# A change to a kernel

A Trainium2 kernel in raw Bass. Each change is traced through the code before it is run; then its result is given, and at the end why.

## The inputs

From the reference program:

~~~python
D_MODEL = 2048
BATCH = 1
SEQ = 512
DEPTH = 1
CHUNK = 64
N_MIXERS = 2
EPS = 1e-6
SSM_EXPAND = 2
D_INNER = SSM_EXPAND * D_MODEL
SSM_HEADDIM = 64
SSM_HEADS = D_INNER // SSM_HEADDIM
SSM_GROUPS = 8
SSM_HEADS_PER_GROUP = SSM_HEADS // SSM_GROUPS
SSM_STATE = 128
SSM_CONV = 4
SSD_CHUNK = CHUNK
CONV_DIM = D_INNER + 2 * SSM_GROUPS * SSM_STATE
SSM_IN = D_INNER + CONV_DIM + SSM_HEADS
DT_MIN = 1e-3
DT_MAX = 1e-1
POOL_EXPAND = 2
D_POOL = POOL_EXPAND * D_MODEL
POOL_WINDOWS = (2, 4, 8, 16)
POOL_GROUPS = len(POOL_WINDOWS)
POOL_GROUP_DIM = D_POOL // POOL_GROUPS
D_MIX = D_MODEL
D_RNN = D_MIX // 2
RNN_BLOCKS = 16
RNN_BLOCK = D_RNN // RNN_BLOCKS
CONV_WIDTH = 4
LRU_C = 8.0
MLA_HEADS = 8
QK_NOPE = 128
QK_ROPE = 64
V_HEAD = 128
D_ATT = MLA_HEADS * V_HEAD
Q_LORA = 512
KV_LORA = 512
ROPE_THETA = 10000.0
Q_BLOCK = 128
IN_SPLITS = (D_RNN, D_RNN, Q_LORA, KV_LORA, QK_ROPE, D_ATT)
D_IN = D_RNN + D_RNN + Q_LORA + KV_LORA + QK_ROPE + D_ATT
ADA_SCALE = 0.5
def setup_inputs(seed=0):
    out = dict(first_inputs(seed))
    for name, value in second_inputs(seed + 1).items():
        if name != "x":
            out[name + "_2"] = value
    return out
def setup_inputs(seed=0):
    import zlib
    import numpy as np
    out = dict(_drawn_inputs(seed))
    spreads = {}
    factors = {'ssm_conv_b': 5.634,
     'b_ada_2': 5.668,
     'conv_b_2': 8.0,
     'b_rg_a_2': 200.0,
     'b_rg_x_2': 64.0,
     'q_a_norm_2': 8.0,
     'w_uq_2': 3.723,
     'kv_a_norm_2': 8.0,
     'q_norm_nope_2': 8.0,
     'q_norm_rope_2': 8.0,
     'k_norm_nope_2': 8.0,
     'k_norm_rope_2': 8.0,
     'w_rg_a_2': 2.772}
    for name, (base, spread) in spreads.items():
        noise = np.random.default_rng([zlib.crc32(name.encode()), seed]).standard_normal(out[name].shape)
        drawn = base * np.exp(spread * noise) if base else spread * noise
        out[name] = __import__('jax').numpy.asarray(drawn.astype(out[name].dtype))
    for name, factor in factors.items():
        out[name] = (out[name] * factor).astype(out[name].dtype)
    return out
~~~

## The kernel

This version passes the check below. Parts that the changes do not touch are left out, as marked.

~~~python
from contextlib import ExitStack
import numpy as np
import concourse.bass as bass
from concourse import mybir
F32 = mybir.dt.float32
F32R = mybir.dt.float32r
I32 = mybir.dt.int32
ALU = mybir.AluOpType
ACT = mybir.ActivationFunctionType
AX_X = mybir.AxisListType.X
P = 128
SEQ = 512
NT = SEQ // P
D = 2048
KB = D // P
EPS = 1e-6
D_INNER = 4096
GROUPS = 8
HPG = 8
HD = 64
HEADS = GROUPS * HPG
STATE = 128
TAPS = 4
CONV_DIM = D_INNER + 2 * GROUPS * STATE
CONV_BLOCKS = CONV_DIM // P
# ... lines 26 to 28 left out
RING = 4
UKT = 4
UCOL = 256
UNIT = UKT * UCOL
# ... lines 33 to 39 stand in the diff
ROW_LN, ROW_QA, ROW_KVA = 96, 112, 116
ROW_NORM = 224
ROW_CONV_B = 256
ROW_SHIFT_B, ROW_SCALE_B = 304, 320
ROW_CONV2_W, ROW_CONV2_B, ROW_LRU = 336, 368, 376
ROW_RG_A, ROW_RG_X, ROW_C = 384, 392, 400
# ... lines 46 to 56 left out
TKT, TCOL = 2, 512
OUT1_UPP = D_INNER // P // TKT
Y_HALF = D_INNER // P // 2
# ... lines 60 to 74 stand in the diff
    return L_OUT1 + (unit - U_OUT1) // RING + (unit > U_OUT1)
LRU_STEPS = 18
PAIR_STEPS = 21
# ... lines 78 to 83 stand in the diff
        self.eng, self.sem, self.n, self.base = eng, sem, 0, 0
    def done(self, instruction):
        instruction.then_inc(self.sem, 1)
        self.n += 1
    def wait(self, behind=0):
        self.eng.wait_ge(self.sem, self.base + (self.n - behind))
# ... lines 90 to 98 left out
def build_program(nc, x, ln_g, final_g, ssm_w_in, ssm_conv_w, ssm_conv_b, ssm_dt_bias, ssm_a_log, ssm_d,
# ... lines 100 to 103 left out
    with ctx:
        sem_names = {}
        def sem(name):
            assert name not in sem_names
            sem_names[name] = ctx.enter_context(nc.semaphore(name))
            return sem_names[name]
        def sb(name, shape, dt=F32, scope=ctx):
            return scope.enter_context(nc.sbuf_tensor(name, shape, dt))
        cs_rows = nc.dram_tensor("cs_rows", (HEADS, SEQ), F32).ap()
# ... lines 113 to 115 left out
        ps = ctx.enter_context(nc.psum_tensor("ps", [P, 8, 512], F32))
        w_raw = sb("w_raw", [P, RING, UNIT])
        w_hi = sb("w_hi", [P, RING, UNIT], F32R)
        w_lo = sb("w_lo", [P, RING, UNIT], F32R)
        ident = sb("ident", [P, P])
        ones = sb("ones", [P, P])
        cols = sb("cols", [P, 4 * P])
# ... lines 123 to 133 left out
        hn_hi = sb("hn_hi", [P, KB, SEQ], F32R, scope1)
        hn_lo = sb("hn_lo", [P, KB, SEQ], F32R, scope1)
        xraw = sb("xraw", [P, 6, 3 + SEQ], F32, scope1)
        tri = sb("tri", [P, P], F32, scope1)
        halves = sb("halves", [2, P], F32, scope1)
        d2 = sb("d_pairs", [2, HEADS // 2], F32, scope1)
        dcol = sb("dcol", [P, HEADS // 2], F32, scope1)
        convc = sb("convc", [P, TAPS + 1, CONV_BLOCKS], F32, scope1)
        prep = sb("prep", [P, 3 * NT, HEADS], F32, scope1)
        silu_c = sb("silu_c", [P, KB], F32, scope1)
        th_c = sb("th_c", [P, KB], F32, scope1)
        scope_x = ExitStack()
        xt = sb("xt", [P, NT, D], F32, scope_x)
        xjunk = sb("xjunk", [P, D], F32, scope_x)
        vrows = sb("vrows", [P, 4, P], F32, scope_x)
        xss = sb("xss", [P, NT], F32, scope_x)
        xrs = sb("xrs", [P, NT], F32, scope_x)
# ... lines 151 to 157 stand in the diff
        xst = sb("xst", [P, GB, SEQ], F32, scope_g)
        th = sb("th", [P, 2, 2, SEQ], F32, scope_g)
# ... lines 160 to 181 left out
        y_parts = [[sb(f"y_{what}{i}", [P, Y_HALF, SEQ], F32R, scope_o) for what in ("hi", "lo")]
                   for i in range(1)]
        y_in = sb("y_in", [P, 2, 2, SEQ], F32, scope_o)
        y_parts += [[sb(f"y_{what}{i}", [P, Y_HALF, SEQ], F32R, scope_o) for what in ("hi", "lo")]
                    for i in range(1, 2)]
# ... lines 187 to 248 left out
        consts_made = sem("consts_made")
        rows_zeroed = sem("rows_zeroed")
        small_landed = sem("small_landed")
        x_landed = [sem(f"x_landed{t}") for t in range(NT)]
        xss_ready = sem("xss_ready")
        x_std_ready = sem("x_std_ready")
        x_normed = sem("x_normed")
        cols_turned = sem("cols_turned")
        cols_ready = sem("cols_ready")
        c_tanh_ready = sem("c_tanh_ready")
        x_turned = sem("x_turned")
        hn_hi_ready = sem("hn_hi_ready")
        hn_lo_ready = sem("hn_lo_ready")
        raw_landed = [sem(f"raw_landed{s}") for s in range(RING)]
        hi_ready = sem("hi_ready")
        lo_ready = sem("lo_ready")
# ... lines 265 to 274 stand in the diff
        cs_turned = sem("cs_turned")
# ... lines 276 to 282 stand in the diff
        z_tanh_ready = sem("z_tanh_ready")
# ... lines 284 to 302 left out
        ada_used = sem("ada_used")
# ... lines 304 to 396 left out
        x1_tok = x1_rows.rearrange("(t p) n -> p t n", p=P)
# ... lines 398 to 404 stand in the diff
        def walk(eng, body, steps=None, per=0):
            body(0, False, True)
            with eng.Fori(1, GROUPS) as g:
# ... lines 408 to 410 left out
            if steps:
                steps.leave(GROUPS - 1, per)
# ... lines 413 to 418 stand in the diff
                n = ap.shape[0]
                sp.dma_start(vrows[r:r + n, t, :], ap).then_inc(small_landed, 16)
# ... lines 421 to 428 stand in the diff
            rows(ROW_CONV_B, ssm_conv_b[0].rearrange("(b c) -> b c", c=P))
            rows(ROW_SHIFT_B, b_ada_2[0, 0:2 * D].rearrange("(b c) -> b c", c=P))
            rows(ROW_CONV2_W, conv_w_2[0].rearrange("k (b c) -> (k b) c", c=P))
            rows(ROW_CONV2_B, conv_b_2[0].rearrange("(b c) -> b c", c=P))
            rows(ROW_LRU, lru_lambda_2[0].rearrange("(b c) -> b c", c=P))
# ... lines 434 to 446 stand in the diff
                for u in range(GU):
                    p, kq = divmod(u, UPP)
# ... lines 449 to 452 left out
                    if p == 0:
                        loads = [(dst[:, :, h * P:(h + 1) * P], src,
                                  g * P + 2 * D_INNER + h * GROUPS * P, P) for h in range(2)]
                    elif p == 3:
                        loads = [(dst[:, k:k + 2, :], src[:, k:k + 2, :], g * GB * P, UCOL) for k in (2, 0)]
# ... lines 458 to 468 stand in the diff
                        used = sp.snap(g * KB + k - 1) if prev else k - 1
# ... lines 470 to 475 left out
            def load(unit, slot, view, src):
                sp.wait_ge(lo_ready, unit)
                sp.dma_start(view, src).then_inc(raw_landed[slot], 16)
# ... lines 479 to 481 left out
            def out1_units(i, us):
                fixed = isinstance(i, int)
                at = i * TCOL if fixed else sp.snap(i * TCOL)
                for u in us:
                    if fixed and u < RING:
                        sp.wait_ge(lo_ready, U_OUT1 + u - RING + 1)
                        for k in range(TKT):
                            sp.dma_start(tok_view(w_raw, u)[:, k, :], w_rows[:, u * TKT + k, 0:TCOL]
                                         ).then_inc(raw_landed[u], 16)
# ... lines 491 to 499 left out
            def load_x1(i):
                fixed = isinstance(i, int)
                at = i * TCOL if fixed else sp.snap(i * TCOL)
                n = i * 16 + 16
                sp.wait_ge(x1_free, n if fixed else sp.snap(n))
# ... lines 505 to 513 left out
            for j in range(Y_HALF // 2, Y_HALF):
                if j == Y_LAST:
                    sp.wait_ge(y_stored, GROUPS * 16)
# ... lines 517 to 519 left out
            sp.wait_ge(yt_free, GROUPS + 1)
            sp.sem_inc(x1_free, 16)
            sp.dma_start(gateb[:], final_g.partition_broadcast(P)).then_inc(gateb_landed, 16)
# ... lines 523 to 535 left out
            sp.wait_ge(unit_used, U_RNN - OUT1_UPP // 2)
# ... lines 537 to 540 left out
            sp.wait_ge(unit_used, U_RNN - 2)
            sp.wait_ge(ada_stored, 16 * GROUPS)
# ... lines 543 to 545 left out
            sp.dma_start(rt_i[:], positions_2[0].rearrange("(t p) -> p t", p=P),
                         allow_slow_non_contiguous=True).then_inc(rope_in_landed, 16)
            sp.dma_start(invf[:], inv_freq.partition_broadcast(P)).then_inc(rope_in_landed, 16)
            sp.wait_ge(x1g_ready, NT * OUT_PANELS)
            sp.dma_start(gateb[:], b_ada_2[0, 2 * D:].partition_broadcast(P)).then_inc(gateb_landed, 16)
            with sp.Fori(1, RNN_PANELS) as i:
                load_panel(i, i * UPP + U_RNN, i * UCOL)
            with sp.Fori(0, QKV_PANELS) as i:
# ... lines 554 to 560 stand in the diff
            ukv_rows = w_ukv_2[0].rearrange("(k p) n -> p k n", p=P)
            with sp.Fori(0, PAIRS) as i:
                for u in range(4):
                    cols_, rows_ = (2 * QH, uq_rows) if u < 2 else (TCOL, ukv_rows)
# ... lines 565 to 569 left out
            def out2_units(i, us):
                fixed = isinstance(i, int)
# ... lines 572 to 576 left out
            def out2_rest(i):
                fixed = isinstance(i, int)
# ... lines 579 to 581 left out
                sp.dma_start(xo[:], x1_tok[:, :, bass.ds(at, TCOL)]).then_inc(xo_landed, 16)
                out2_units(i, range(RING, OUT2_UPP))
            out2_units(0, range(RING))
            sp.wait_ge(unit_used, U_OUT2)
# ... lines 586 to 592 left out
        def _(pool):
            st = Steps(pool, pool_step)
            nc.gpsimd.memset(vrows[:], 0.0).then_inc(rows_zeroed, 1)
# ... lines 596 to 605 left out
            st.done(nc.gpsimd.affine_select(out=halves[:], in_=halves[:], compare_op=ALU.is_ge, fill=0.0,
                                            base=HD - 1, pattern=[[-1, P]], channel_multiplier=HD))
            st.wait()
# ... lines 609 to 617 stand in the diff
                pool.dma_start(csb[:, c % 2, :, :], src.partition_broadcast(P)).then_inc(csb_landed[c % 2], 16)
# ... lines 619 to 621 left out
            def body(g, prev, cur):
# ... lines 623 to 631 left out
                if cur:
                    pool.wait_ge(ada_used, g * KB + KB)
# ... lines 634 to 652 left out
            pool.wait_ge(h_lo_ready, KB)
# ... lines 654 to 664 left out
            pool.wait_ge(unit_used, U_PAIR)
# ... lines 666 to 677 left out
            with pool.Fori(0, PAIRS) as g:
# ... lines 679 to 695 left out
                nc.gpsimd.tensor_tensor(qpe[:, :, :, 0:ROPE // 2], rt[0][:], rt[1][:], ALU.subtract)
                nc.gpsimd.tensor_tensor(qpe[:, :, :, ROPE // 2:], rt[2][:], rt[3][:], ALU.add
                                        ).then_inc(rope_turned, 1)
# ... lines 699 to 745 stand in the diff
                nc.scalar.activation(xraw[:, 2 * j:2 * j + 2, 3:], ps[:, b:b + 2, :], ACT.Copy
# ... lines 747 to 754 left out
                nc.scalar.activation(th[:, j % 2, :, :], src, ACT.Tanh).then_inc(conv_tanh_ready, 1)
# ... lines 756 to 767 stand in the diff
            def chunk_exps(gp, c):
                act.wait_ge(wa_ready, gp * NQ + c + 1)
                nc.scalar.activation(we[:], wa[:], ACT.Exp).then_inc(we_ready, 1)
                act.wait_ge(seg_ready, gp * NQ + c + 1)
                nc.scalar.activation(seg[:], seg[:], ACT.Exp).then_inc(decay_ready, 1)
            def body(g, prev, cur):
                gp = g - 1
# ... lines 775 to 783 stand in the diff
                    if prev and u in (3, 6, 9, 12):
# ... lines 785 to 795 left out
            def split_hi(unit, slot, landed):
                act.wait_ge(raw_landed[slot], landed * 16)
                act.wait_ge(unit_used, unit - RING + 1)
                nc.scalar.activation(w_hi[:, slot, :], w_raw[:, slot, :], ACT.Copy).then_inc(hi_ready, 1)
# ... lines 800 to 802 left out
            def y_hi(j):
                for b in (2 * j, 2 * j + 1):
                    if b % 2 == 0:
                        act.wait_ge(y_in_landed[j % 2], 16 * (j // 2 + 1))
                    if b == 0:
# ... lines 808 to 815 stand in the diff
                if j == Y_HALF // 2 + 1:
                    act.wait_ge(gated, GROUPS)
                    nc.scalar.activation(gz[:], yt[:], ACT.Square).then_inc(y_squared, 1)
                if j == Y_LAST - 1:
                    act.wait_ge(yt_free, GROUPS + 1)
# ... lines 821 to 823 left out
            nc.scalar.activation(yrs, yrs, ACT.Sqrt).then_inc(ysq_std_ready, 1)
            def x1_squares(i):
# ... lines 826 to 834 left out
                act.dma_start(x1_tok[:, :, bass.ds(i * TCOL, TCOL)], x1p[:]).then_inc(x1_free, 16)
# ... lines 836 to 847 left out
            for n, r in ((1, x1rs), (2, x1rr)):
                act.wait_ge(x1_mean_ready, n)
                nc.scalar.activation(r, r, ACT.Sqrt).then_inc(x1_std_ready, 1)
# ... lines 851 to 917 left out
            def pair(g, prev, cur):
                gp = g - 1
                for k in range(8):
# ... lines 921 to 949 left out
                    if cur and k == 5:
                        act.wait_ge(nrm_ready, g + 1)
                        nc.scalar.activation(nrm[:], nrm[:], ACT.Sqrt).then_inc(nrm_std_ready, 1)
                if cur:
                    act.wait_ge(pair_turned, g + 1)
                    nc.scalar.activation(qt[:], ps[:, 0:2, :], ACT.Copy, scale=gain_c[:, 0:1])
                    nc.scalar.activation(kt[:], ps[:, 2:4, :], ACT.Copy, scale=gain_c[:, 1:2]).then_inc(qk_ready, 1)
                    act.wait_ge(pe_turned, g + 2)
                    nc.scalar.activation(qpt[:], ps[:, 4, :], ACT.Copy).then_inc(qk_ready, 1)
# ... lines 959 to 963 left out
            act.wait_ge(unit_used, U_OUT2)
            for b in range(KB):
                src = xr[:, b, :] if b < 8 else ga[:, b - 8, :]
                nc.scalar.activation(y2_hi[:, b, :], src, ACT.Copy).then_inc(y2_hi_ready, 1)
            def out2_panel(i, last):
# ... lines 969 to 972 left out
                if last:
                    for t in range(NT):
                        act.wait_ge(o_ready, i + t + 1)
                        act.dma_start(out_tok[:, t, i * TCOL:(i + 1) * TCOL], oo[:, t, :]).then_inc(out_stored, 16)
                    return
                act.wait_ge(o_ready, i + 1)
                act.dma_start(out_tok[:, :, bass.ds(i * TCOL, TCOL)], oo[:]).then_inc(out_stored, 16)
# ... lines 980 to 982 left out
            act.wait_ge(out_stored, 16 * (OUT_PANELS + NT))
# ... lines 984 to 1036 stand in the diff
                st.wait()
                st.done(nc.vector.tensor_tensor(s1[:], s1[:], e[:], ALU.mult))
# ... lines 1039 to 1055 left out
            def take_cs():
                dve.wait_ge(cs_summed, 1)
                nc.vector.tensor_copy(prep[:, NT:2 * NT, :], ps[:, 4, 0:NT * HEADS].rearrange(
# ... lines 1059 to 1065 stand in the diff
                st.done(nc.vector.tensor_copy(gd[:], dcol[:, bass.ds(gp * GB, GB)]))
            def conv_constants(g):
                st.done(nc.vector.tensor_copy(gconv[:, :, 0:2], convc[:, :, D_INNER // P:].rearrange(
                    "p k (j g) -> p k j g", g=GROUPS)[:, :, :, bass.ds(g, 1)].rearrange("p k j g -> p k (j g)")))
                st.done(nc.vector.tensor_copy(gconv[:, :, 2:6], convc[:, :, bass.ds(g * GB, GB)]))
            def ada_rows(g, k):
                dve.wait_ge(ada_landed[k % 2], (g * (KB // 2) + k // 2 + 1) * 16)
# ... lines 1073 to 1078 left out
                dve.wait_ge(ada_used, g * KB + k)
# ... lines 1080 to 1170 left out
            def body(g, prev, cur):
                gp = g - 1
                if prev:
                    group_constants(gp)
                    st.wait()
# ... lines 1176 to 1186 stand in the diff
                    if prev and u == 0:
                        z_silu(gp, 1)
                        if not cur:
                            dve.wait_ge(z_acc_freed, 3 * GROUPS)
# ... lines 1191 to 1216 left out
            def split_lo(unit, slot):
                dve.wait_ge(hi_ready, unit + 1)
                nc.vector.tensor_tensor(w_lo[:, slot, :], w_raw[:, slot, :], w_hi[:, slot, :].bitcast(F32),
                                        ALU.subtract).then_inc(lo_ready, 1)
            def out1_lo(i, u):
                split_lo(i * OUT1_UPP + (U_OUT1 + u), u % RING)
            def y_lo(j):
                for b in (2 * j, 2 * j + 1):
                    dve.wait_ge(y_hi_ready, b + 1)
                    nc.vector.scalar_tensor_tensor(y_block(b, 1), y_in[:, j % 2, b % 2, :],
                                                   cols[:, ROW_NORM + b:ROW_NORM + b + 1],
                                                   y_block(b, 0).bitcast(F32), ALU.mult, ALU.subtract
# ... lines 1229 to 1236 stand in the diff
                    dve.wait_ge(yt_ready, GROUPS * NQ)
                    nc.vector.tensor_tensor(yt[:], yt[:], gz[:], ALU.mult).then_inc(gated, 1)
                if j == Y_HALF // 2 + 2:
                    dve.wait_ge(yt_free, GROUPS)
# ... lines 1241 to 1249 left out
            mean_eps(yrs, ps[:, 4, 0:NT], D_INNER, 4 * EPS).then_inc(ysq_mean_ready, 1)
# ... lines 1251 to 1253 left out
            def x1_panel(i):
                dve.wait_ge(x_in_landed, i * 16 + 16)
                for t in range(NT):
                    if t < NT - 1:
                        dve.wait_ge(d_bank_done, i * (NT - 1) + t + 1)
                    else:
                        dve.wait_ge(unit_used, i * OUT1_UPP + (U_OUT1 + OUT1_UPP))
# ... lines 1261 to 1589 left out
            dve.wait_ge(y2_lo_ready, KB)
            dve.sem_inc(out_stored, 16)
            def out2_panel(i, last):
                for u in range(OUT2_UPP):
                    if u == OUT2_UPP - 1:
                        dve.wait_ge(xo_landed, i * 16 + 16)
                        dve.wait_ge(out_stored, i * 16 + 16)
                        for t in range(NT):
                            if t < NT - 1:
                                dve.wait_ge(z_bank_done, i * (NT - 1) + t + 1)
                            else:
                                dve.wait_ge(unit_used, i * OUT2_UPP + (U_OUT2 + OUT2_UPP))
# ... lines 1602 to 1615 left out
            out2_panel(OUT_PANELS - 1, True)
# ... lines 1617 to 1656 stand in the diff
                    mm = nc.tensor.matmul(ps[:, 4, t * HEADS:(t + 1) * HEADS], tri[:], dtv[5][:, t, :],
# ... lines 1658 to 1664 left out
            def project(g, u):
                p, kq = divmod(u, UPP)
                s = u % RING
                if kq == 0:
                    if p == 0:
                        if not isinstance(g, int) or g:
# ... lines 1671 to 1677 stand in the diff
                    for k in range(UKT):
                        kb = kq * UKT + k
                        w = [unit_ap(r, s)[:, k, n * P:(n + 1) * P] for r in (w_hi, w_lo)]
# ... lines 1681 to 1684 left out
                mm.then_inc(unit_used, 1)
# ... lines 1686 to 1715 left out
            def body(g, prev, cur):
                gp = g - 1
# ... lines 1718 to 1726 stand in the diff
                    if prev and u in (3, 6, 9, 12):
# ... lines 1728 to 1732 left out
            def tok_unit(unit_wait, slot, n, lhs, kb0, first, last, freed=None, done=None):
                pe.wait_ge(lo_ready, unit_wait)
# ... lines 1735 to 1744 left out
                mm.then_inc(unit_used, 1)
# ... lines 1746 to 1787 left out
            def panels(part, unit, count, lru=None):
                with pe.Fori(0, count) as i:
                    for u in range(UPP):
                        pe.wait_ge(lo_ready, i * UPP + (unit + u + 1))
                        if part == 0:
                            pe.wait_ge(h_lo_ready, (u + 1) * UKT)
# ... lines 1794 to 1803 left out
                        mm.then_inc(unit_used, 1)
# ... lines 1805 to 1813 left out
            panels(1, U_RNN + 16, 4)
# ... lines 1815 to 1821 stand in the diff
                    w = [unit_ap(r, u, ROPE)[:, k, :] for r in (w_hi, w_lo)]
                    mm = three(ps[0:ROPE, 0, :], *w, h_hi[:, kb, :], h_lo[:, kb, :], kb == 0, kb == KB - 1)
                mm.then_inc(unit_used, 1)
# ... lines 1825 to 1948 left out
~~~

## The check

Each version is built for the chip and then run in the instruction-level simulator with its race detector on. The run must end, and the outputs must be finite and agree with the reference within bounds. A version can fail by a data race, a semaphore race, a deadlock, NaN or inf, wrong values, a read of memory that it has not written, or a refusal by the build. The simulator fills memory that was never written with NaN and refuses most reads of bytes that still belong to an earlier tile.

## Change 1, to the kernel above

~~~diff
--- before.py
+++ after.py
@@ -33,7 +33,7 @@
 UPP = KB // UKT
 PANELS = 5
 GU = PANELS * UPP
-DT_UNITS = KB // UKT
+KR_UNITS = KB // UKT
 ADA = 3 * D
 ADA_COLS = ADA // GROUPS
 ROW_CONV_W = (0, 48, 128, 176)
@@ -60,15 +60,15 @@
 Y_LAST = (D_INNER // P - GB) // 2
 OUT2_UPP = KB // TKT
 OUT_PANELS = D // TCOL
-U_OUT1 = DT_UNITS + GROUPS * GU
-L_OUT1 = 1 + GROUPS * (GU // RING + 2)
+U_OUT1 = GROUPS * GU
+L_OUT1 = GROUPS * (GU // RING + 2)
 AHEAD = 2
 U_RNN = U_OUT1 + OUT_PANELS * OUT1_UPP
 RNN_PANELS, QKV_PANELS, GA_PANELS = 8, 4, 4
 U_QKV = U_RNN + RNN_PANELS * UPP
 U_GA = U_QKV + QKV_PANELS * UPP
 U_KR = U_GA + GA_PANELS * UPP
-U_PAIR = U_KR + DT_UNITS
+U_PAIR = U_KR + KR_UNITS
 U_OUT2 = U_PAIR + PAIRS * 4
 U_END = U_OUT2 + OUT_PANELS * OUT2_UPP
 def landed_before(unit):
@@ -78,6 +78,8 @@
 ROUND = 1.5 * 2 ** 23
 PI32 = 3.1415925
 TURN = (6.28125, 2.0 ** -9 - 2.0 ** -16, 2 * np.pi - 6.28125 - 2.0 ** -9 + 2.0 ** -16)
+X_BANKS = 6
+X_EARLY = 5
 LAST_SCAN = (1, 2, 4, 5, 7, 8, 10, 11)
 class Steps:
     def __init__(self, eng, sem):
@@ -151,7 +153,10 @@
         bias_b = sb("bias_b", [P, HEADS], F32, scope_x)
         alog_b = sb("alog_b", [P, HEADS], F32, scope_x)
         dtv = [sb(f"dtv{i}", [P, NT, HEADS], F32, scope_x) for i in range(6)]
-        cs_t = sb("cs_t", [HEADS, SEQ], F32, scope_x)
+        dt_raw = sb("dt_raw", [P, KB, HEADS], F32, scope_x)
+        dt_w = sb("dt_w", [P, KB, 2, HEADS], F32R, scope_x)
+        dt_t = sb("dt_t", [P, SEQ], F32, scope_x)
+        cs_t = dt_t[0:HEADS, :]
         scope_x.close()
         scope_g = ExitStack()
         bct = sb("bct", [P, 2, SEQ], F32, scope_g)
@@ -265,10 +270,11 @@
         unit_used = sem("unit_used")
         dve_step = sem("dve_step")
         pool_step = sem("pool_step")
+        dt_landed = sem("dt_landed")
+        dt_w_ready = sem("dt_w_ready")
         dt_taken = sem("dt_taken")
         dt_turned = sem("dt_turned")
-        dt_abs_ready = sem("dt_abs_ready")
-        dt_exp_ready = sem("dt_exp_ready")
+        softplus_ready = sem("softplus_ready")
         adt_ready = sem("adt_ready")
         cs_summed = sem("cs_summed")
         cs_ready = sem("cs_ready")
@@ -276,7 +282,6 @@
         cs_t_ready = sem("cs_t_ready")
         cs_stored = sem("cs_stored")
         ecs_ready = sem("ecs_ready")
-        pads_zeroed = sem("pads_zeroed")
         x_acc_freed = sem("x_acc_freed")
         z_half_done = sem("z_half_done")
         z_acc_freed = sem("z_acc_freed")
@@ -398,7 +403,7 @@
         out_tok = out[0].rearrange("(t p) n -> p t n", p=P)
         w_in_rows = ssm_w_in[0].rearrange("(k p) n -> p k n", p=P)
         w_ada_rows = w_ada_2[0].rearrange("(k p) n -> p k n", p=P)
-        SMALL = 19
+        SMALL = 16
         def unit_ap(ring, slot, cols_=UCOL):
             return ring[:, slot, 0:UKT * cols_].rearrange("p (k n) -> p k n", k=UKT)
         block = ctx.enter_context(nc.Block())
@@ -413,6 +418,8 @@
             body(GROUPS, True, False)
         @block.sync
         def _(sp):
+            for t in range(NT):
+                sp.dma_start(xt[:, t, :], x[0, t * P:(t + 1) * P, :]).then_inc(x_landed[t], 16)
             sp.wait_ge(rows_zeroed, 1)
             def rows(start, ap):
                 t, r = divmod(start, P)
@@ -421,8 +428,6 @@
             for k in range(TAPS):
                 rows(ROW_CONV_W[k], ssm_conv_w[0, k].rearrange("(b c) -> b c", c=P))
             rows(ROW_LN, ln_g[0].rearrange("(b c) -> b c", c=P))
-            for t in range(NT):
-                sp.dma_start(xt[:, t, :], x[0, t * P:(t + 1) * P, :]).then_inc(x_landed[t], 16)
             rows(ROW_QA, q_a_norm_2[0].rearrange("(b c) -> b c", c=P))
             rows(ROW_KVA, kv_a_norm_2[0].rearrange("(b c) -> b c", c=P))
             rows(ROW_NORM, ssm_norm_g[0].rearrange("(b c) -> b c", c=P))
@@ -434,13 +439,12 @@
             rows(ROW_RG_A, b_rg_a_2[0].rearrange("(b c) -> b c", c=P))
             rows(ROW_RG_X, b_rg_x_2[0].rearrange("(b c) -> b c", c=P))
             rows(ROW_C, c_2[0].rearrange("(b c) -> b c", c=P))
-            sp.dma_start(bias_b[:], ssm_dt_bias[0].partition_broadcast(P)).then_inc(small_landed, 16)
-            sp.dma_start(alog_b[:], ssm_a_log[0].partition_broadcast(P)).then_inc(small_landed, 16)
-            sp.dma_start(d2[:], ssm_d[0].rearrange("(b h) -> h b", h=2),
-                         allow_slow_non_contiguous=True).then_inc(small_landed, 16)
-            for u in range(DT_UNITS):
-                sp.dma_start(unit_ap(w_raw, u, HEADS), w_in_rows[:, u * UKT:(u + 1) * UKT,
-                             D_INNER + CONV_DIM:]).then_inc(raw_landed[u], 16)
+            def load_dt():
+                sp.dma_start(dt_raw[:], w_in_rows[:, :, D_INNER + CONV_DIM:]).then_inc(dt_landed, 16)
+                sp.dma_start(bias_b[:], ssm_dt_bias[0].partition_broadcast(P)).then_inc(dt_landed, 16)
+                sp.dma_start(alog_b[:], ssm_a_log[0].partition_broadcast(P)).then_inc(dt_landed, 16)
+                sp.dma_start(d2[:], ssm_d[0].rearrange("(b h) -> h b", h=2),
+                             allow_slow_non_contiguous=True).then_inc(dt_landed, 16)
             def body(g, prev, cur):
                 if not cur:
                     return
@@ -458,11 +462,14 @@
                     else:
                         at = (D_INNER if p < 3 else 0) + (p - 1) % 2 * UCOL
                         loads = [(dst, src, g * GB * P + at, UCOL)]
-                    wait = sp.snap(g * GU + u + DT_UNITS - RING + 1) if prev else u + DT_UNITS - RING + 1
+                    wait = sp.snap(g * GU + u - RING + 1) if prev else u - RING + 1
                     loads = [(to, rows_, sp.snap(at) if prev else at, n) for to, rows_, at, n in loads]
-                    sp.wait_ge(lo_ready, wait)
+                    if prev or u >= RING:
+                        sp.wait_ge(lo_ready, wait)
                     for to, rows_, at, n in loads:
                         sp.dma_start(to, rows_[:, :, bass.ds(at, n)]).then_inc(raw_landed[s], 16)
+                    if not prev and u == RING - 1:
+                        load_dt()
                     k = u - AHEAD
                     if 0 <= k < KB:
                         ada_at = sp.snap(g * ADA_COLS) if prev else 0
@@ -554,7 +561,7 @@
                 load_panel(i, i * UPP + U_QKV, i * UCOL + COL_QKV)
             with sp.Fori(0, GA_PANELS) as i:
                 load_panel(i, i * UPP + U_GA, i * UCOL + COL_GA)
-            for u in range(DT_UNITS):
+            for u in range(KR_UNITS):
                 load(U_KR + u - RING + 1, u, unit_ap(w_raw, u, ROPE),
                      w2_rows[:, u * UKT:(u + 1) * UKT, COL_KR:COL_KR + ROPE])
             uq_rows = w_uq_2[0].rearrange("(k p) n -> p k n", p=P)
@@ -609,9 +616,9 @@
             st.done(nc.gpsimd.memset(ysq[:], 0.0))
             st.wait()
             pool.sem_inc(consts_made, 1)
-            nc.gpsimd.memset(xraw[:], 0.0).then_inc(pads_zeroed, 1)
+            nc.gpsimd.memset(xraw[:], 0.0).then_inc(consts_made, 1)
             pool.wait_ge(cs_t_ready, 1)
-            pool.dma_start(cs_rows, cs_t[:]).then_inc(cs_stored, 16)
+            pool.dma_start(cs_rows, cs_t).then_inc(cs_stored, 16)
             pool.wait_ge(cs_stored, 16)
             def load_cs(g, c):
                 src = cs_rows[bass.ds(g * HPG, HPG), c * Q:(c + 1) * Q]
@@ -699,47 +706,52 @@
             st.leave(PAIRS, 6)
         @block.scalar
         def _(act):
+            act.wait_ge(consts_made, 1)
+            nc.scalar.activation(th_c[:], ones[:, 0:KB], ACT.Sqrt)
+            def x_std(t):
+                act.wait_ge(dve_step, (1, 2, 4, 6)[t])
+                nc.scalar.activation(xrs[:, t:t + 1], xrs[:, t:t + 1], ACT.Sqrt).then_inc(x_std_ready, 1)
             for t in range(NT):
                 act.wait_ge(x_landed[t], 16)
                 if t:
                     act.wait_ge(xss_ready, t)
                 nc.scalar.activation(xjunk[:], xt[:, t, :], ACT.Square, accum_out=xss[:, t:t + 1]
                                      ).then_inc(xss_ready, 1)
-            act.wait_ge(dve_step, 1)
-            nc.scalar.activation(xrs[:], xrs[:], ACT.Sqrt).then_inc(x_std_ready, 1)
+                if t:
+                    x_std(t - 1)
+            x_std(NT - 1)
+            def hi(g, u):
+                s = u % RING
+                fixed = isinstance(g, int)
+                ahead = u // GU
+                n = u % GU
+                act.wait_ge(raw_landed[s], (g * 7 + 7 * ahead + 2 + n // RING + n // (3 * UPP)) * 16)
+                if not fixed or g or u >= RING:
+                    act.wait_ge(unit_used, g * GU + u - RING + 1)
+                nc.scalar.activation(w_hi[:, s, :], w_raw[:, s, :], ACT.Copy).then_inc(hi_ready, 1)
             act.wait_ge(cols_ready, 1)
+            for kb in range(KB):
+                if kb % UKT == 0 and kb // UKT < AHEAD:
+                    hi(0, kb // UKT)
+                act.wait_ge(x_turned, kb + 1)
+                nc.scalar.activation(hn_hi[:, kb, :], ps[:, 2 + kb % X_BANKS, :], ACT.Copy,
+                                     scale=cols[:, ROW_LN + kb:ROW_LN + kb + 1]).then_inc(hn_hi_ready, 1)
             nc.scalar.activation(th_c[:], cols[:, ROW_C:ROW_C + KB], ACT.Tanh, scale=0.5
                                  ).then_inc(c_tanh_ready, 1)
-            def hi(g, u):
-                s = u % RING
-                before = g * GU + u + DT_UNITS if g is not None else u
-                if g is None:
-                    act.wait_ge(raw_landed[s], 16)
-                    n = UKT * HEADS
-                else:
-                    ahead = u // GU
-                    n = u % GU
-                    act.wait_ge(raw_landed[s], (g * 7 + 7 * ahead + 1 + 2 + n // RING + n // (3 * UPP)) * 16)
-                    act.wait_ge(unit_used, before - RING + 1)
-                    n = UNIT
-                nc.scalar.activation(w_hi[:, s, 0:n], w_raw[:, s, 0:n], ACT.Copy).then_inc(hi_ready, 1)
-            for u in range(DT_UNITS):
-                hi(None, u)
-            for kb in range(KB):
-                act.wait_ge(x_turned, kb + 1)
-                nc.scalar.activation(hn_hi[:, kb, :], ps[:, kb % 8, :], ACT.Copy,
-                                     scale=cols[:, ROW_LN + kb:ROW_LN + kb + 1]).then_inc(hn_hi_ready, 1)
-            act.wait_ge(pads_zeroed, 1)
+            act.wait_ge(consts_made, 2)
+            def dt_hi():
+                act.wait_ge(dt_landed, 16 * 4)
+                nc.scalar.activation(dt_w[:, :, 0, :], dt_raw[:], ACT.Copy).then_inc(dt_w_ready, 1)
             def dt_exp():
-                act.wait_ge(dt_abs_ready, 1)
+                act.wait_ge(softplus_ready, 1)
                 nc.scalar.activation(dtv[1][:], dtv[1][:], ACT.Exp, scale=-1.0)
-                nc.scalar.activation(alog_b[:], alog_b[:], ACT.Exp).then_inc(dt_exp_ready, 1)
+                nc.scalar.activation(alog_b[:], alog_b[:], ACT.Exp).then_inc(softplus_ready, 1)
             def cs_exp():
                 act.wait_ge(cs_ready, 1)
                 nc.scalar.activation(prep[:, 2 * NT:3 * NT, :], prep[:, NT:2 * NT, :], ACT.Exp
                                      ).then_inc(ecs_ready, 1)
             def take_raw(g, j):
-                act.wait_ge(unit_used, g * GU + (j + 1) * UPP + DT_UNITS)
+                act.wait_ge(unit_used, g * GU + (j + 1) * UPP)
                 if not isinstance(g, int) or g:
                     act.wait_ge(conv_summed, g * 3)
                 b = 2 * (j % 2)
@@ -756,12 +768,12 @@
             def z_tanh(g, j):
                 act.wait_ge(conv_done, g * 3 + 2 + j)
                 if j == 0:
-                    act.wait_ge(unit_used, g * GU + (4 + j) * UPP + DT_UNITS)
+                    act.wait_ge(unit_used, g * GU + (4 + j) * UPP)
                     nc.scalar.activation(th[:, 1, :, :], ps[:, 2:4, :], ACT.Tanh, scale=0.5).then_inc(z_tanh_ready, 1)
                     return
                 for b in range(2):
                     if b:
-                        act.wait_ge(unit_used, g * GU + (4 + j) * UPP + DT_UNITS)
+                        act.wait_ge(unit_used, g * GU + (4 + j) * UPP)
                     else:
                         act.wait_ge(z_half_done, g + 1)
                     nc.scalar.activation(th[:, 0, b, :], ps[:, b, :], ACT.Tanh, scale=0.5).then_inc(z_tanh_ready, 1)
@@ -775,9 +787,11 @@
                 for u in range(GU):
                     if cur:
                         hi(g, u + AHEAD)
-                    if not prev and u == 0:
+                    if not prev and u == 1:
+                        dt_hi()
+                    if not prev and u == 6:
                         dt_exp()
-                    if not prev and u == 3:
+                    if not prev and u == 9:
                         cs_exp()
                     if prev and u == 0:
                         z_tanh(gp, 1)
@@ -808,8 +822,6 @@
                         act.wait_ge(unit_used, U_OUT1)
                     nc.scalar.activation(y_block(b, 0), y_in[:, j % 2, b % 2, :], ACT.Copy,
                                          scale=cols[:, ROW_NORM + b:ROW_NORM + b + 1]).then_inc(y_hi_ready, 1)
-            for u in range(AHEAD):
-                hi(0, u)
             walk(act, body)
             act.wait_ge(yt_ready, GROUPS * NQ)
             for j in range(Y_HALF // 2, Y_HALF):
@@ -984,53 +996,72 @@
         @block.vector
         def _(dve):
             st = Steps(dve, dve_step)
-            dve.wait_ge(xss_ready, NT)
-            st.done(nc.vector.tensor_scalar(xrs[:], xss[:], 1.0 / D, EPS, ALU.mult, ALU.add))
-            dve.wait_ge(x_std_ready, 1)
-            st.done(nc.vector.reciprocal(xrs[:], xrs[:]))
-            st.wait()
-            for t in range(NT):
-                nc.vector.tensor_scalar(xt[:, t, :], xt[:, t, :], xrs[:, t:t + 1], None, ALU.mult
-                                        ).then_inc(x_normed, 1)
+            def x_var(t):
+                dve.wait_ge(xss_ready, t + 1)
+                st.done(nc.vector.tensor_scalar(xrs[:, t:t + 1], xss[:, t:t + 1], 1.0 / D, EPS, ALU.mult, ALU.add))
+            def x_scale(t):
+                dve.wait_ge(x_std_ready, t + 1)
+                st.done(nc.vector.reciprocal(xrs[:, t:t + 1], xrs[:, t:t + 1]))
+                st.wait()
+                for n in range(NT if t == NT - 1 else 1):
+                    size = TCOL if t == NT - 1 else D
+                    at = slice(n * size, (n + 1) * size)
+                    nc.vector.tensor_scalar(xt[:, t, at], xt[:, t, at], xrs[:, t:t + 1], None, ALU.mult
+                                            ).then_inc(x_normed, 1)
+            x_var(0)
+            for t in range(1, NT):
+                x_var(t)
+                x_scale(t - 1)
             dve.wait_ge(cols_turned, 1)
             nc.vector.tensor_copy(cols[:], ps[:, 7, :]).then_inc(cols_ready, 1)
-            dve.wait_ge(cols_turned, 2)
-            st.done(nc.vector.tensor_copy(dcol[:], ps[:, 6, 0:HEADS // 2]))
+            x_scale(NT - 1)
             dve.wait_ge(cols_ready, 1)
-            for k in range(TAPS + 1):
-                at = ROW_CONV_W[k] if k < TAPS else ROW_CONV_B
-                st.done(nc.vector.tensor_scalar(convc[:, k, :], cols[:, at:at + CONV_BLOCKS], 0.5, None, ALU.mult))
-            dve.wait_ge(c_tanh_ready, 1)
-            st.done(nc.vector.scalar_tensor_tensor(silu_c[:], th_c[:], 1.0, cols[:, ROW_C:ROW_C + KB],
-                                                   ALU.add, ALU.mult))
-            st.wait()
-            st.done(nc.vector.tensor_scalar(silu_c[:], silu_c[:], 0.5, None, ALU.mult))
+            def conv_and_c():
+                for k in range(TAPS + 1):
+                    at = ROW_CONV_W[k] if k < TAPS else ROW_CONV_B
+                    st.done(nc.vector.tensor_scalar(convc[:, k, :], cols[:, at:at + CONV_BLOCKS], 0.5, None,
+                                                    ALU.mult))
+                dve.wait_ge(c_tanh_ready, 1)
+                st.done(nc.vector.scalar_tensor_tensor(silu_c[:], th_c[:], 1.0, cols[:, ROW_C:ROW_C + KB],
+                                                       ALU.add, ALU.mult))
+                st.wait()
+                st.done(nc.vector.tensor_scalar(silu_c[:], silu_c[:], 0.5, None, ALU.mult))
             def lo(g, u):
                 s = u % RING
-                n = UKT * HEADS if g is None else UNIT
-                dve.wait_ge(hi_ready, u + 1 if g is None else g * GU + u + DT_UNITS + 1)
-                nc.vector.tensor_tensor(w_lo[:, s, 0:n], w_raw[:, s, 0:n], w_hi[:, s, 0:n].bitcast(F32),
+                dve.wait_ge(hi_ready, g * GU + u + 1)
+                nc.vector.tensor_tensor(w_lo[:, s, :], w_raw[:, s, :], w_hi[:, s, :].bitcast(F32),
                                         ALU.subtract).then_inc(lo_ready, 1)
-            for u in range(DT_UNITS):
-                lo(None, u)
             for kb in range(KB):
+                if kb % UKT == 0 and kb // UKT < AHEAD:
+                    lo(0, kb // UKT)
                 dve.wait_ge(hn_hi_ready, kb + 1)
-                nc.vector.scalar_tensor_tensor(hn_lo[:, kb, :], ps[:, kb % 8, :],
+                nc.vector.scalar_tensor_tensor(hn_lo[:, kb, :], ps[:, 2 + kb % X_BANKS, :],
                                                cols[:, ROW_LN + kb:ROW_LN + kb + 1],
                                                hn_hi[:, kb, :].bitcast(F32), ALU.mult, ALU.subtract
                                                ).then_inc(hn_lo_ready, 1)
             v, e, s1, s2, pl, adt = dtv
-            dve.wait_ge(unit_used, DT_UNITS)
-            nc.vector.tensor_copy(cs_t[:], ps[0:HEADS, 0, :]).then_inc(dt_taken, 1)
-            dve.wait_ge(dt_turned, 1)
-            for t in range(NT):
-                st.done(nc.vector.tensor_tensor(v[:, t, :], ps[:, 4, t * HEADS:(t + 1) * HEADS], bias_b[:], ALU.add))
-            st.wait()
-            st.done(nc.vector.tensor_scalar(e[:], v[:], -1.0, None, ALU.mult))
-            st.wait()
-            nc.vector.tensor_tensor(e[:], e[:], v[:], ALU.max).then_inc(dt_abs_ready, 1)
+            conv_and_c()
+            def dt_lo():
+                dve.wait_ge(dt_w_ready, 1)
+                nc.vector.tensor_tensor(dt_w[:, :, 1, :], dt_raw[:], dt_w[:, :, 0, :].bitcast(F32), ALU.subtract
+                                        ).then_inc(dt_w_ready, 1)
+            def take_dt():
+                dve.wait_ge(dt_turned, 1)
+                nc.vector.tensor_copy(dt_t[:], ps[:, 4, :]).then_inc(dt_taken, 1)
+            def dt_abs():
+                dve.wait_ge(dt_turned, 2)
+                sums = ps[:, 5, :].rearrange("p (t k h) -> p t k h", t=NT, k=2)
+                st.done(nc.vector.tensor_copy(dcol[:], ps[:, 6, 0:HEADS // 2]))
+                st.done(nc.vector.tensor_tensor(v[:], sums[:, :, 0, :], bias_b[:].unsqueeze(1).broadcast_to(
+                    [P, NT, HEADS]), ALU.add))
+                st.wait()
+                st.done(nc.vector.tensor_tensor(v[:], v[:], sums[:, :, 1, :], ALU.add))
+                st.wait()
+                st.done(nc.vector.tensor_scalar(e[:], v[:], -1.0, None, ALU.mult))
+                st.wait()
+                nc.vector.tensor_tensor(e[:], e[:], v[:], ALU.max).then_inc(softplus_ready, 1)
             def softplus():
-                dve.wait_ge(dt_exp_ready, 1)
+                dve.wait_ge(softplus_ready, 2)
                 st.done(nc.vector.tensor_scalar(s1[:], e[:], 2.0, None, ALU.add))
                 st.wait()
                 st.done(nc.vector.reciprocal(s1[:], s1[:]))
@@ -1059,7 +1090,7 @@
                     "p (t h) -> p t h", t=NT)).then_inc(cs_ready, 1)
             def take_cs_rows():
                 dve.wait_ge(cs_turned, 1)
-                nc.vector.tensor_copy(cs_t[:], ps[0:HEADS, 5, :]).then_inc(cs_t_ready, 1)
+                nc.vector.tensor_copy(cs_t, ps[0:HEADS, 5, :]).then_inc(cs_t_ready, 1)
                 dve.wait_ge(ecs_ready, 1)
             def group_constants(gp):
                 st.done(nc.vector.tensor_copy(gprep[:], prep[:, :, bass.ds(gp * HPG, HPG)]))
@@ -1176,11 +1207,17 @@
                 for u in range(GU):
                     if cur:
                         lo(g, u + AHEAD)
-                    if not prev and u == 0:
+                    if not prev and u == 1:
+                        dt_lo()
+                    if not prev and u == 4:
+                        take_dt()
+                    if not prev and u == 6:
+                        dt_abs()
+                    if not prev and u == 7:
                         softplus()
-                    if not prev and u == 2:
+                    if not prev and u == 9:
                         take_cs()
-                    if not prev and u == 4:
+                    if not prev and u == 11:
                         take_cs_rows()
                     if not prev and u == 15:
                         dve.wait_ge(cs_stored, 16)
@@ -1229,8 +1266,6 @@
                                                    ).then_inc(y_lo_ready, 1)
             def mean_eps(out_, in_, n, eps=EPS):
                 return nc.vector.tensor_scalar(out_, in_, 1.0 / n, eps, ALU.mult, ALU.add)
-            for u in range(AHEAD):
-                lo(0, u)
             walk(dve, body, st, 46)
             for j in range(Y_HALF // 2, Y_HALF):
                 if j == Y_HALF // 2 + 1:
@@ -1617,40 +1652,48 @@
         @block.tensor
         def _(pe):
             pe.wait_ge(consts_made, 1)
-            for kb in range(KB):
-                if kb < 1:
-                    pe.wait_ge(x_normed, NT)
-                if kb >= 8:
-                    pe.wait_ge(hn_lo_ready, kb - 7)
-                if kb == 6:
-                    pe.wait_ge(small_landed, SMALL * 16)
-                    for t in range(4):
-                        mm = nc.tensor.transpose(ps[:, 7, t * P:(t + 1) * P], vrows[:, t, :], ident[:])
-                    mm.then_inc(cols_turned, 1)
-                    nc.tensor.matmul(ps[:, 6, 0:HEADS // 2], halves[:], d2[:], start=True, stop=True
-                                     ).then_inc(cols_turned, 1)
-                    pe.wait_ge(dve_step, 3)
-                    pe.wait_ge(cols_ready, 1)
+            def turn_x(t, kb):
+                return nc.tensor.transpose(ps[:, 2 + kb % X_BANKS, t * P:(t + 1) * P],
+                                           xt[:, t, kb * P:(kb + 1) * P], ident[:])
+            def turn_block(kb):
+                if kb >= X_BANKS:
+                    pe.wait_ge(hn_lo_ready, kb - X_BANKS + 1)
+                pe.wait_ge(x_normed, NT + kb // (KB // NT))
                 for t in range(NT):
-                    mm = nc.tensor.transpose(ps[:, kb % 8, t * P:(t + 1) * P], xt[:, t, kb * P:(kb + 1) * P], ident[:])
+                    mm = turn_x(t, kb)
                 mm.then_inc(x_turned, 1)
+            for t in range(NT - 1):
+                pe.wait_ge(x_normed, t + 1)
+                for kb in range(X_EARLY):
+                    turn_x(t, kb)
+            pe.wait_ge(small_landed, SMALL * 16)
+            for t in range(4):
+                mm = nc.tensor.transpose(ps[:, 7, t * P:(t + 1) * P], vrows[:, t, :], ident[:])
+            mm.then_inc(cols_turned, 1)
+            for kb in range(X_EARLY):
+                pe.wait_ge(x_normed, NT + kb // (KB // NT))
+                turn_x(NT - 1, kb).then_inc(x_turned, 1)
+            pe.wait_ge(cols_ready, 1)
+            for kb in range(X_EARLY, 2 * UKT):
+                turn_block(kb)
             def three(out_, a_hi, a_lo, b_hi, b_lo, start, stop):
                 nc.tensor.matmul(out_, a_hi, b_hi, start=start, stop=False)
                 nc.tensor.matmul(out_, a_hi, b_lo, start=False, stop=False)
                 return nc.tensor.matmul(out_, a_lo, b_hi, start=False, stop=stop)
-            for u in range(DT_UNITS):
-                pe.wait_ge(lo_ready, u + 1)
-                pe.wait_ge(hn_lo_ready, max((u + 1) * UKT, 9))
-                for k in range(UKT):
-                    kb = u * UKT + k
-                    w = [unit_ap(r, u, HEADS)[:, k, :] for r in (w_hi, w_lo)]
-                    mm = three(ps[0:HEADS, 0, :], *w, hn_hi[:, kb, :], hn_lo[:, kb, :], kb == 0, kb == KB - 1)
-                mm.then_inc(unit_used, 1)
-            pe.wait_ge(dt_taken, 1)
-            for t in range(NT):
-                mm = nc.tensor.transpose(ps[:, 4, t * HEADS:(t + 1) * HEADS], cs_t[:, t * P:(t + 1) * P],
-                                         ident[0:HEADS, 0:HEADS])
-            mm.then_inc(dt_turned, 1)
+            def project_dt():
+                pe.wait_ge(dt_w_ready, 2)
+                for kb in range(KB):
+                    nc.tensor.matmul(ps[:, 4, :], dt_w[:, kb, :, :].rearrange("p k h -> p (k h)"), hn_hi[:, kb, :],
+                                     start=kb == 0, stop=False)
+                    mm = nc.tensor.matmul(ps[0:HEADS, 4, :], dt_w[:, kb, 0, :], hn_lo[:, kb, :], start=False,
+                                          stop=kb == KB - 1)
+                mm.then_inc(dt_turned, 1)
+            def turn_dt():
+                pe.wait_ge(dt_taken, 1)
+                for t in range(NT):
+                    nc.tensor.transpose(ps[:, 5, t * P:(t + 1) * P], dt_t[:, t * P:(t + 1) * P], ident[:])
+                nc.tensor.matmul(ps[:, 6, 0:HEADS // 2], halves[:], d2[:], start=True, stop=True
+                                 ).then_inc(dt_turned, 1)
             def sum_cs():
                 for t in range(NT):
                     pe.wait_ge(adt_ready, t + 1)
@@ -1671,7 +1714,9 @@
                             pe.wait_ge(z_acc_freed, g * 3 - 1)
                     elif p >= 2:
                         pe.wait_ge(x_acc_freed, g * 3 + p - 1)
-                pe.wait_ge(lo_ready, g * GU + u + DT_UNITS + 1)
+                pe.wait_ge(lo_ready, g * GU + u + 1)
+                if isinstance(g, int) and g == 0 and u < UPP:
+                    pe.wait_ge(hn_lo_ready, (u + 1) * UKT)
                 for n in range(2):
                     if u == 0 and n == 1 and (not isinstance(g, int) or g):
                         pe.wait_ge(z_acc_freed, g * 3)
@@ -1718,9 +1763,16 @@
                 for u in range(GU):
                     if cur:
                         project(g, u)
-                    if not prev and u == 1:
+                    if not prev and u < 2:
+                        for kb in range((u + 2) * UKT, (u + 3) * UKT):
+                            turn_block(kb)
+                    if not prev and u == 3:
+                        project_dt()
+                    if not prev and u == 5:
+                        turn_dt()
+                    if not prev and u == 8:
                         sum_cs()
-                    if not prev and u == 3:
+                    if not prev and u == 10:
                         turn_cs()
                     if prev and u in (1, 4, 7, 10):
                         chunk_turn(gp, u // 3)
@@ -1815,7 +1867,7 @@
             panels(2, U_QKV, 4, 0)
             panels(3, U_GA, 4, 4)
             pe.wait_ge(f_bank_freed, 34)
-            for u in range(DT_UNITS):
+            for u in range(KR_UNITS):
                 pe.wait_ge(lo_ready, U_KR + u + 1)
                 for k in range(UKT):
                     kb = u * UKT + k
~~~

### Trace

1. The hunks, in order.
- Constants: DT_UNITS becomes KR_UNITS (4); U_OUT1 164→160, L_OUT1 57→56; X_BANKS=6 and X_EARLY=5 are new.
- SBUF: `cs_t` becomes a view of `dt_t`; `dt_raw`, `dt_w` and `dt_t` join scope_x.
- Semaphores: `dt_landed`, `dt_w_ready`, `softplus_ready` are new; `pads_zeroed` merges into `consts_made`; SMALL becomes 16.
- SP: x loads go first, `load_dt` follows unit 3, and the first four units have no `lo_ready` wait.
- Pool: the xraw memset increments `consts_made`.
- ACT: Sqrt per row tile, `hi(0,0..1)` inside the hn loop, `dt_hi` at u=1, `dt_exp` at 6, `cs_exp` at 9.
- DVE: `x_var`/`x_scale`, `conv_and_c`, `dt_lo`, `take_dt`, `dt_abs`, then the later stages at 7, 9, 11.
- PE: early transposes in banks 2..7, blocks 8..15 inside group 0, the dt projection in bank 4 and its turn in bank 5.

2. Counts. The row loads are four CONV_W, then LN, QA, KVA, NORM, CONV_B, SHIFT_B, CONV2_W, CONV2_B, LRU, RG_A, RG_X, C: 16 = SMALL. `load_dt` issues four DMAs, and ACT waits for `16 * 4`.
 Each slot receives per group five loads plus one extra for p=0 and one for p=3, so 7. At unit 0 ACT waits (0+2+0+0)*16 = 32, the two p=0 halves. At unit 4 it waits 48. At unit 12 (p=3) it waits (2+3+1)*16 = 96: two, one, one, then two more. After eight groups 56 = L_OUT1, and U_OUT1 = 160 stays a multiple of RING. These close.

3. Start of x. The DVE step count runs `x_var(0)` 1, `x_var(1)` 2, reciprocal 0 3, `x_var(2)` 4, reciprocal 1 5, `x_var(3)` 6. ACT waits `(1, 2, 4, 6)[t]`, exactly the `x_var(t)` values. Could the two engines block? `x_scale(0)` needs `x_std_ready` 1, which ACT gives after Square 1; DVE's `x_var(1)` needs only `xss_ready` 2. No cycle. `x_normed` reaches 3 after three tiles, then 7 in quarters of 512 columns; PE waits `NT + kb // 4`, so 4 for kb 0..3 and 7 for kb 12..15. Closed.

4. `consts_made`. Could a wait for 1 be met by the xraw memset? `pool.sem_inc(consts_made, 1)` stands after `st.wait()` and before that memset, so the first increment is the constants'. ACT waits for 2 before touching xraw. The early Sqrt writes `th_c`, which Tanh writes again; the wait on `xss_ready` 1 comes from a later instruction of the FIFO ACT queue, which closes that pair.

5. Banks of the transposes. kb 0..4 use banks 2..6, while the cols transposes use 7. kb=5 uses 7 and follows `pe.wait_ge(cols_ready, 1)`. kb=6 returns to bank 2 and waits `hn_lo_ready` 1, the last reader of block 0. kb 8..11 use 4,5,6,7 and kb 12..15 use 2,3,4,5. Project units 0..3 use banks 0 and 1. Unit 4 writes banks 2 and 3; the wait at u=3 is `(3 + 1) * UKT` = 16, so every block is read. Project 0 waits `hn_lo_ready` 4 and project 1 waits 8, both turned before them. No deadlock: `lo(0,0)` and `lo(0,1)` are issued at kb 0 and 4 of the DVE loop, and project 2 needs `lo(0,2)`, after that loop, whose blocks PE has already turned.

6. dt arithmetic. `dt_w[:, kb]` is 128 columns, hi then lo. Partitions 0..63 of bank 4 collect hi·hi plus hi·`hn_lo`; 64..127 collect lo·hi. The only start is at kb=0 over all four quadrants, so the narrow matmul adds where bits are set. Partitions 64..127 never see a stop; the Trainium skill (PSUM page) says `last_mm` has no observable effect. `dt_turned` 1 is on the last matmul, and the copy to `dt_t` precedes `dt_taken`. The transposes give [token, t, k, h], which `sums` reads as such. Each DVE add has one PSUM input. Values agree with the three-product sum.

7. Who writes the operands. PE's `d2` and DVE's `bias_b` are ordered by `dt_landed` 64 → `dt_hi` → `dt_w_ready`. ACT itself waited before Exp on `alog_b`. Bank 6 gets the d matmul after block 10 was read; `dcol` is copied after `dt_turned` 2. `sum_cs` reuses bank 4 after `dt_taken`; `turn_cs` reuses bank 5 after the softplus chain that read it. `cs_t` overwrites `dt_t` after `cs_turned`, behind `turn_dt` on PE.

8. Blocking in group 0. `project_dt` (u=3) needs DVE u=1; `take_dt` (u=4) needs it; `turn_dt` (5) precedes `dt_abs` (6); ACT's `dt_exp` (6) precedes `softplus` (7); `sum_cs` (8) precedes `take_cs` (9) and `cs_exp` (9); `turn_cs` (10) precedes `take_cs_rows` (11). At DVE u=9, `lo(0,11)` needs `unit_used` 8, given before `sum_cs` can block. No cycle among printed lines.

9. Aliasing. scope_x closes before scope_g, so both start at the same bytes. In scope_x, xt takes 32768, xjunk 8192 and vrows 2048; bias, alog and dtv run to about 49.7 KB, and the new buffers add 14336 B to about 64 KB. Visible scope_g tensors bct, xst and th lie over xt, last read by PE at u=1; `take_raw` needs `unit_used` 4. dtv now lives until u=8 instead of u=1, beside conv scratch whose lines (160–181) are left out. That overlap cannot be settled here. `cs_t` was already live past that point in the passing code.

10. Removed waits. The old dt block had an `st.wait()` before the walk, after the last write of `silu_c`. Now `conv_and_c` ends with `st.done(...silu_c...)` and no wait. Who reads `silu_c` next? Presumably `ada_rows` on the same engine, and the Trainium skill (Vector engine page) reports stale reads of a [P,1] operand that the next op takes with no semaphore between. From `lo(0,6)` at u=4 the write is ordered, through `hi` waiting `unit_used` 3 and PE waiting `lo_ready` 3. Before u=4 this chain does not order it: `lo(0,5)` needs only `unit_used` 2. The call site and body of `ada_rows` are left out, as are possible `st.wait()` calls around `conv_constants`. SP's `k = u - AHEAD` hints at an early first call, so the risk is real but not shown. convc itself is covered by the `st.wait()` inside `conv_and_c`.

11. Weighing. Counts, banks, arithmetic and ordering of the printed lines close. The residual risks are both races: `silu_c` read before u=4, and longer-lived dtv/`dt_w` under scope_g scratch. Neither is established. The riskiest new access in print is unit 4's write to banks 2 and 3, closed by `pe.wait_ge(hn_lo_ready, (u + 1) * UKT)`. The forecast is a pass, with a data race as the alternative.

Verdict before the run: it passes the check (chance of passing: 60 in 100).

### Result

The version failed with a data race.

~~~text
RaceCondition: Single-core race (core 0)
READ(silu_c) without proper synchronization with prior op WRITE(silu_c) which is DVE instruction #41, but this READ is only synchronized with DVE instructions through #40.
Prior Instruction I-2588 : DVE TensorScalarPtr wait:S[dve_step]>=14 out=[dt.float32@silu_c_set:[[16, 128], [1, 16]]] in=[dt.float32@silu_c_set:[[16, 128], [1, 16]], 0.5] op0=AluOpType.mult reverse0=False op1=AluOpType.bypass reverse1=False apply_transpose=False is_tensor_scalar_addr=False is_scalar_tensor_tensor=False is_tensor_tensor_scan=False negate_second_output=False  update:S[dve_step]++1
Current Instruction I-2592 : DVE TensorScalarPtr wait:S[ada_landed0]>=16 out=[dt.float32@ada_acc_set:[[768, 128], [1, 768]]] in=[dt.float32@ada_raw_set:[[1536, 128], [1, 768]], dt.float32@silu_c_set:[[16, 128], [1, 1]]] op0=AluOpType.mult reverse0=False op1=AluOpType.bypass reverse1=False apply_transpose=False is_tensor_scalar_addr=False is_scalar_tensor_tensor=False is_tensor_tensor_scan=False negate_second_output=False  update:S[ada_used]++1
~~~

## Why change 1 failed

Another version passed the same check. Against the failing version:

~~~diff
--- before.py
+++ after.py
@@ -1026,6 +1026,7 @@
                                                        ALU.add, ALU.mult))
                 st.wait()
                 st.done(nc.vector.tensor_scalar(silu_c[:], silu_c[:], 0.5, None, ALU.mult))
+                st.wait()
             def lo(g, u):
                 s = u % RING
                 dve.wait_ge(hi_ready, g * GU + u + 1)
@@ -1683,10 +1684,14 @@
             def project_dt():
                 pe.wait_ge(dt_w_ready, 2)
                 for kb in range(KB):
-                    nc.tensor.matmul(ps[:, 4, :], dt_w[:, kb, :, :].rearrange("p k h -> p (k h)"), hn_hi[:, kb, :],
-                                     start=kb == 0, stop=False)
-                    mm = nc.tensor.matmul(ps[0:HEADS, 4, :], dt_w[:, kb, 0, :], hn_lo[:, kb, :], start=False,
-                                          stop=kb == KB - 1)
+                    if kb:
+                        nc.tensor.matmul(ps[0:HEADS, 4, :], dt_w[:, kb - 1, 0, :], hn_lo[:, kb - 1, :],
+                                         start=False, stop=False)
+                    if kb == KB - 1:
+                        nc.tensor.matmul(ps[0:HEADS, 4, :], dt_w[:, kb, 0, :], hn_lo[:, kb, :],
+                                         start=False, stop=False)
+                    mm = nc.tensor.matmul(ps[:, 4, :], dt_w[:, kb, :, :].rearrange("p k h -> p (k h)"),
+                                          hn_hi[:, kb, :], start=kb == 0, stop=kb == KB - 1)
                 mm.then_inc(dt_turned, 1)
             def turn_dt():
                 pe.wait_ge(dt_taken, 1)
~~~

The rule is the message's own, that a DVE read must be synchronized past the DVE instruction that wrote the bytes. `conv_and_c` ends with `st.done(nc.vector.tensor_scalar(silu_c[:], silu_c[:], 0.5, ...))` and nothing waits for that step.

Counted from the code, steps are four `x_var`, four reciprocals, five convc writes and the first silu_c write. That makes 14, the wait printed on I-2588. In instructions there are 8 such, 7 scalings, the cols copy, two `lo`, 16 hn_lo, five convc and one silu_c. That makes 40, so the final write is #41.

I-2592 waits only for `ada_landed0` at 16, a DMA's count, and multiplies by a [P,1] column of silu_c.

In the passing kernel the block after silu_c ran `st.wait()` twice before the walk, and those counts include silu_c's step. The change moved them into `dt_abs` at u == 6.

The added `st.wait()` waits for step 15, so the read is ordered after the write. The diff's other hunk reorders the matmuls of `project_dt` on PE and moves the last `stop` from the narrow matmul to the full-width one; it does not touch silu_c. The Vector engine page reports stale reads for a [P,1] scalar operand used by the next op, but says one intervening DVE op removes that. `lo(0, 2)` probably intervenes, but the call site of `ada_rows` is left out, so harm on a chip is unclear.

The trace in hindsight. Step 10 found the right write, the right reader and the missing wait. It then called the risk "real but not shown", and step 11 forecast a pass. It allowed for unseen `st.wait()` calls and an unseen late first call.

Printed code leaned the other way. SP's `k = u - AHEAD` puts the first ada load at u=2, before the u=4 from which step 10 itself found the write ordered by the `lo` chain. The removed lines held the old waits, and nothing printed replaced them. The exact place of the read was not printed, so high confidence was not available, but a race deserved the higher rank.

Step 6 closed the missing stop on partitions 64 to 127 with a page about hardware, which says nothing of the simulator. What the checker does there in the failing version is not run.

Step 9's suspicion about dtv under scope_g scratch was not reported. The one-line wait does not alter that layout, and the passing version met no such error.

The 14336 B in step 9 is gross. `cs_t` already took 2048 B, so growth is 12288 B.

To carry over. When a block is moved later on an engine's queue, list every earlier write that its waits also covered, and check that each same-engine reader, above all one taking a [P,1] scalar operand, still has a wait past that write.
